# A change to a kernel

A Trainium2 kernel in Tile for eight cores. Each change is traced through the code before it is run; then its result is given, and at the end why.

## The inputs

From the reference program:

~~~python
D_MODEL = 1024
BATCH = 1
SEQ = 512
DEPTH = 2
N_MIXERS = 2
N_A = (DEPTH + 1) // 2
N_B = DEPTH // 2
D_FF = 2816
LRU_WIDTH = D_MODEL
LRU_HEADS = 16
LRU_HEAD_DIM = LRU_WIDTH // LRU_HEADS
LRU_C = 8.0
CONV_WIDTH = 4
SG_WIDTH = D_MODEL
SG_HEADS = 8
SG_HEAD_DIM = SG_WIDTH // SG_HEADS
CHUNK = 128
NORM_EPS = 1e-6
kernel_name = "hybrid_rglru_chunked_gmlp_macaron"
_drawn_inputs = setup_float32
def setup_float32(seed: int = 0) -> dict:
    key = jax.random.key(0)
    ks = jax.random.split(key, 32)
    f32 = jnp.float32
    def nrm(k, shape, fan_in):
        return jax.random.normal(k, shape, f32) * (fan_in ** -0.5)
    def gain(k, shape):
        return 1.0 + 0.05 * jax.random.normal(k, shape, f32)
    def small(k, shape):
        return 0.01 * jax.random.normal(k, shape, f32)
    x = jax.random.normal(ks[0], (BATCH, SEQ, D_MODEL), f32)
    a0 = jax.random.uniform(ks[14], (N_A, LRU_WIDTH), f32, 0.9, 0.999)
    p0 = a0 ** (1.0 / LRU_C)
    rec_lambda = jnp.log(p0) - jnp.log1p(-p0)
    return {
        "x": x,
        "ffn1_norm": gain(ks[1], (DEPTH, D_MODEL)),
        "ffn1_w_in": nrm(ks[2], (DEPTH, D_MODEL, 2 * D_FF), D_MODEL),
        "ffn1_w_out": nrm(ks[3], (DEPTH, D_FF, D_MODEL), D_FF),
        "mix_norm": gain(ks[4], (DEPTH, D_MODEL)),
        "ffn2_norm": gain(ks[5], (DEPTH, D_MODEL)),
        "ffn2_w_in": nrm(ks[6], (DEPTH, D_MODEL, 2 * D_FF), D_MODEL),
        "ffn2_w_out": nrm(ks[7], (DEPTH, D_FF, D_MODEL), D_FF),
        "rec_w_in": nrm(ks[8], (N_A, D_MODEL, 2 * LRU_WIDTH), D_MODEL),
        "rec_conv_w": nrm(ks[9], (N_A, CONV_WIDTH, LRU_WIDTH), CONV_WIDTH),
        "rec_conv_b": small(ks[10], (N_A, LRU_WIDTH)),
        "rec_gate_a_w": nrm(ks[11], (N_A, LRU_HEADS, LRU_HEAD_DIM, LRU_HEAD_DIM), LRU_HEAD_DIM),
        "rec_gate_a_b": small(ks[12], (N_A, LRU_HEADS, LRU_HEAD_DIM)),
        "rec_gate_x_w": nrm(ks[13], (N_A, LRU_HEADS, LRU_HEAD_DIM, LRU_HEAD_DIM), LRU_HEAD_DIM),
        "rec_gate_x_b": small(ks[15], (N_A, LRU_HEADS, LRU_HEAD_DIM)),
        "rec_lambda": rec_lambda,
        "rec_w_out": nrm(ks[16], (N_A, LRU_WIDTH, D_MODEL), LRU_WIDTH),
        "sg_w_in": nrm(ks[17], (N_B, D_MODEL, 2 * SG_WIDTH), D_MODEL),
        "sg_v_norm": gain(ks[18], (N_B, SG_WIDTH)),
        "sg_w_s": nrm(ks[19], (N_B, SG_HEADS, CHUNK, CHUNK), CHUNK),
        "sg_b_s": 1.0 + 0.1 * jax.random.normal(ks[20], (N_B, SG_HEADS, CHUNK), f32),
        "sg_w_out": nrm(ks[21], (N_B, SG_WIDTH, D_MODEL), SG_WIDTH),
        "final_norm": gain(ks[22], (D_MODEL,)),
    }
def setup_float32(seed=0):
    import zlib
    import numpy as np
    out = dict(_drawn_inputs(seed))
    spreads = {}
    factors = {'rec_gate_a_b': 48.25, 'rec_gate_x_b': 32.603, 'sg_v_norm': 3.62}
    for name, (base, spread) in spreads.items():
        noise = np.random.default_rng([zlib.crc32(name.encode()), seed]).standard_normal(out[name].shape)
        drawn = base * np.exp(spread * noise) if base else spread * noise
        out[name] = __import__('jax').numpy.asarray(drawn.astype(out[name].dtype))
    for name, factor in factors.items():
        out[name] = (out[name] * factor).astype(out[name].dtype)
    return out
def setup_inputs():
    return {k: jnp.asarray(v).astype(jnp.bfloat16) for k, v in setup_float32(0).items()}
~~~

## The kernel

This version passes the check below. Parts that the changes do not touch are left out, as marked.

~~~python
from concourse import mybir
import concourse.bass as bass
from concourse.masks import make_identity
BF = mybir.dt.bfloat16
F32 = mybir.dt.float32
I32 = mybir.dt.int32
ALU = mybir.AluOpType
ACTF = mybir.ActivationFunctionType
AX = mybir.AxisListType
NCH = 4
T = 128
D = 1024
KT = 8
FF = 352
EPS = 1e-6
NS = 6
MAGIC = 1597463007.0
GROUP = [list(range(8))]
ALL = ("core_a", "core_b", "hbm")
def input_shard_spec():
    return {
        "ffn1_w_out": (None, ALL, None),
        "ffn2_w_out": (None, ALL, None),
        "rec_conv_w": (None, None, ALL),
        "rec_conv_b": (None, ALL),
        "rec_gate_a_w": (None, ALL, None, None),
        "rec_gate_a_b": (None, ALL, None),
        "rec_gate_x_w": (None, ALL, None, None),
        "rec_gate_x_b": (None, ALL, None),
        "rec_lambda": (None, ALL),
        "rec_w_out": (None, ALL, None),
        "sg_v_norm": (None, ALL),
        "sg_w_s": (None, ALL, None, None),
        "sg_b_s": (None, ALL, None),
        "sg_w_out": (None, ALL, None),
    }
class Buf:
    def __init__(self, pool, tag, shape, dt, bufs):
        self.pool, self.tag, self.shape, self.dt, self.bufs = pool, tag, shape, dt, bufs
# ... lines 40 to 44 left out
class Op:
    __slots__ = ("eng", "dur", "fn", "deps", "lat", "key", "bufs", "end", "n", "succ", "ready", "idx", "tail")
class Plan:
    SAME = {"PE": 0.0, "ACT": 0.13, "DVE": 0.13, "POOL": 0.06, "SP": 0.0}
    def __init__(self):
        self.ops = []
    def op(self, eng, dur, fn, deps=(), bufs=(), lat=0.0, c=0, bonus=0.0):
        o = Op()
        o.eng, o.dur, o.fn, o.lat = eng, dur, fn, lat
        o.deps = [d for d in deps if d is not None]
        o.bufs = list(bufs)
        for b in o.bufs:
            b.users += 1
        o.key = bonus - 5.0 * c
        o.end = None
        o.succ = []
        o.idx = len(self.ops)
        self.ops.append(o)
        return o
    def _delay(self, a, b):
        if a.eng == b.eng and a.lat == 0.0:
            return self.SAME[a.eng]
        return 0.2 + a.lat
    def run(self):
        for o in self.ops:
            o.n = len(o.deps)
            o.ready = 0.0
            for d in o.deps:
                d.succ.append(o)
        for o in reversed(self.ops):
            o.tail = o.dur + max([self._delay(o, s) + s.tail for s in o.succ], default=0.0)
        cand = [o for o in self.ops if o.n == 0]
        free = {e: 0.0 for e in self.SAME}
        slots = {}
        left = {}
        releases = []
        now = 0.0
        done = 0
        events = []
        while done < len(self.ops):
            for r in [r for r in releases if r[0] <= now + 1e-9]:
                slots[r[1]] -= 1
                releases.remove(r)
            progressed = True
            while progressed:
                progressed = False
                for e in free:
                    if free[e] > now + 1e-9:
                        continue
                    best = None
                    for o in cand:
                        if o.eng != e or o.ready > now + 1e-9:
                            continue
                        need = {}
                        for b in o.bufs:
                            if not b.taken:
                                need[b.tag] = need.get(b.tag, 0) + 1
                        lim = {b.tag: b.bufs for b in o.bufs}
                        if any(slots.get(t, 0) + k > lim[t] for t, k in need.items()):
                            continue
                        if best is None or o.tail + o.key > best.tail + best.key:
                            best = o
                    if best is None:
                        continue
                    o = best
                    cand.remove(o)
                    for b in o.bufs:
                        if not b.taken:
                            b.taken = True
                            slots[b.tag] = slots.get(b.tag, 0) + 1
                            b.t = b.pool.tile(b.shape, b.dt, name=b.tag, tag=b.tag, bufs=b.bufs)
                            left[id(b)] = b.users
                    o.fn()
                    o.end = now + o.dur
                    free[e] = o.end
                    for b in o.bufs:
                        left[id(b)] -= 1
                        if left[id(b)] == 0:
                            releases.append((o.end + 0.2, b.tag))
                            events.append(o.end + 0.2)
                    events.append(o.end)
                    for s in o.succ:
                        s.n -= 1
                        t = o.end + self._delay(o, s)
                        s.ready = max(s.ready, t)
                        if s.n == 0:
                            cand.append(s)
                            events.append(s.ready)
                    done += 1
                    progressed = True
            later = [t for t in events if t > now + 1e-9]
            if not later:
                assert done == len(self.ops), "schedule stuck"
                break
            now = min(later)
            events = later
        return max(o.end + o.lat for o in self.ops)
# ... lines 142 to 168 stand in the diff
        win[key] = wp.tile([128, KT, 2, 384], BF, name=f"wi_{key}")
        wout[key] = wp.tile([128, 3, D], BF, name=f"wo_{key}")
    for key in ("rec", "sg"):
        mwin[key] = wp.tile([128, KT, 2, 128], BF, name=f"mwi_{key}")
        mwout[key] = wp.tile([128, D], BF, name=f"mwo_{key}")
# ... lines 174 to 242 stand in the diff
    dve.memset(epst[:], 0.0)
    hi = 1.02519989013671875e-3
    dve.memset(epst[0:1, :], hi)
    dve.memset(epst[32:33, :], EPS * D - hi)
    gw = wp.tile([128, 256], BF, name="gw")
    dve.memset(gw[:], 0.0)
    one1 = wp.tile([1, 128], BF, name="one1")
    dve.memset(one1[:], 1.0)
    rbuf = wp.tile([128, 3 + NCH * T], BF, name="rbuf")
    dve.memset(rbuf[:, 0:3], 0.0)
# ... lines 253 to 259 stand in the diff
    wsm = wp.tile([128, 128], BF, name="wsm")
    wsT = wp.tile([128, 128], BF, name="wsT")
    cdiag = wp.tile([128, 4, 128], BF, name="cdiag")
    adst = [[wp.tile([128, 8, 128], BF, name=f"ad{s}_{c}") for c in range(NCH)] for s in range(2)]
    gdst = [[wp.tile([128, 8, 128], BF, name=f"gd{s}_{c}") for c in range(NCH)] for s in range(2)]
    odst = [gdst[(NS - 1) % 2][c][:].rearrange("p r f -> p (r f)") for c in range(NCH)]
    sdst = [wp.tile([128, 8], F32, name=f"sd_{c}") for c in range(NCH)]
    def ad(s, c):
        return adst[s % 2][c]
# ... lines 269 to 287 stand in the diff
            cc.wait_inc(sem, inc, acquire=[dst_ap])
        def rsqrt(v, dep, p, n, c, bonus, vbufs):
            cost = 0.065 + n / 960.0
            y = B("rsy0" + str(n), [p, n], I32, 3)
            o = P.op("DVE", cost, lambda: dve.tensor_scalar(y[:], v().bitcast(I32), -0.5, MAGIC, ALU.mult, ALU.add),
                     [dep], [y] + vbufs, c=c, bonus=bonus)
            yap = lambda y=y: y[:].bitcast(F32)
            yb = y
            for it in range(2):
                t, t2, yn = (B(f"rs{q}{it}_{n}", [p, n], F32, 3) for q in "abc")
                o = P.op("DVE", cost, lambda t=t, yap=yap: dve.tensor_tensor(t[:], yap(), yap(), ALU.mult),
                         [o], [t, yb], c=c, bonus=bonus)
                o = P.op("DVE", cost, lambda t=t, t2=t2: dve.scalar_tensor_tensor(t2[:], t[:], -0.5, v(), ALU.mult, ALU.mult),
                         [o], [t, t2] + vbufs, c=c, bonus=bonus)
                o = P.op("DVE", cost, lambda t2=t2, yn=yn, yap=yap: dve.scalar_tensor_tensor(
                    yn[:], t2[:], 1.5, yap(), ALU.add, ALU.mult), [o], [t2, yn, yb], c=c, bonus=bonus)
                yb = yn
                yap = lambda yn=yn: yn[:]
            return yb, o
        wm = PB("y", [128, 512])
        P.op("PE", 3.5, lambda: [pe.matmul(wm[:], warm[:, 0:128], warm[:], start=True, stop=True) for _ in range(8)], [], [wm], bonus=1000)
        np1 = PB("m", [128, 16], BF)
        o = P.op("PE", 0.1, lambda: pe.transpose(np1[:], n1[:], ident[0:16, 0:16]), [], [np1], bonus=900)
# ... lines 311 to 362 stand in the diff
        osp = P.op("ACT", 2.8, rec_params, [p_ready])
        def rec_params2():
            dve.tensor_scalar(sp2[:], sp2[:], 2.0, None, ALU.mult)
            dve.tensor_scalar(hb[:, 0:1], col("ba"), 0.5, None, ALU.mult)
            dve.tensor_scalar(hb[:, 1:2], col("bx"), 0.5, None, ALU.mult)
            for i in range(2):
                for h in range(2):
                    dve.tensor_copy(gw[h * 64:(h + 1) * 64, i * 128 + h * 64:i * 128 + (h + 1) * 64],
                                    gwr[h * 64:(h + 1) * 64, i, :])
# ... lines 372 to 378 stand in the diff
        o = P.op("PE", 0.1, lambda: pe.transpose(wsp[:], wsm[:], ident[:]), [o], [wsp])
        def sgp():
            dve.tensor_copy(wsT[:], wsp[:])
# ... lines 382 to 389 stand in the diff
            evs = []
            for half in range(2):
                y = PB("y", [128, 4, 128])
                def mm(half=half, y=y):
# ... lines 394 to 401 stand in the diff
                    act_.activation(yv[:, half * 4:(half + 1) * 4], y[:].rearrange("p m (s t) -> p m s t", s=8),
                                    ACTF.Copy, scale=scale)
                evs.append(P.op("ACT", 0.48, ev, [o], [y, ysend], c=c, bonus=2))
            return P.op("POOL", 0.1, lambda: send(ysend[:], ad(s, c)[:], rearrange="R p S f -> S p R f"),
                        evs, [ysend], lat=1.5, c=c, bonus=20)
        def in_proj(s, c, deps, w, gu, m, ps, sl):
            def mm():
                for k in range(KT):
                    pe.matmul(sl(ps), w[:, k, gu, m * 128:(m + 1) * 128], rhs(s, c, k), start=(k == 0), stop=(k == KT - 1))
            return P.op("PE", KT * 0.067, mm, deps, [ps], c=c)
        def ffn(s, c, key, scale, deps):
            w = win[key]
            g = PB("g", [128, 3, 128])
            u = PB("u", [128, 3, 128])
            og = [in_proj(s, c, deps, w, 0, m, g, lambda ps, m=m: ps[:, m, :]) for m in range(3)]
            ou = [in_proj(s, c, deps + og, w, 1, m, u, lambda ps, m=m: ps[:, m, :]) for m in range(3)]
            sg = B("sgt", [128, 3, 128], F32, 2)
            a = B("act", [128, 3, 128], BF, 2)
            o = P.op("ACT", 0.4, lambda: act_.activation(sg[:], g[:], ACTF.Silu), og, [g, sg], c=c)
            o = P.op("DVE", 0.47, lambda: dve.tensor_tensor(a[:], sg[:], u[:], ALU.mult), [o] + ou, [sg, u, a], c=c, bonus=2)
            return out_proj(s, c, o, a, lambda k: a[:, k, :], wout[key], 3, scale)
        def gelu2(ps, sl, dep, nm, odt, c):
            x2, z, z2, th = (B(nm + q, [128, T]) for q in ("x2", "z", "z2", "th"))
            g2 = B(nm + "g2", [128, T], odt)
            o = P.op("ACT", 0.16, lambda: act_.activation(x2[:], sl(ps), ACTF.Square), [dep], [ps, x2], c=c)
            o = P.op("ACT", 0.2, lambda: act_.activation(z[:], x2[:], ACTF.Copy, scale=0.044715, bias=1.0), [o], [x2, z], c=c)
            o = P.op("DVE", 0.2, lambda: dve.tensor_tensor(z2[:], z[:], sl(ps), ALU.mult), [o], [z, z2, ps], c=c)
            o = P.op("ACT", 0.2, lambda: act_.activation(th[:], z2[:], ACTF.Tanh, scale=0.7978845608028654), [o], [z2, th], c=c)
            o = P.op("DVE", 0.2, lambda: dve.scalar_tensor_tensor(g2[:], th[:], 1.0, sl(ps), ALU.add, ALU.mult), [o], [th, ps, g2], c=c)
            return g2, o
        scan_dep = [None]
        def rec(s, c, deps):
            w = mwin["rec"]
            ps = PB("g", [128, 2, 128])
            opr = in_proj(s, c, deps, w, 1, 0, ps, lambda p: p[:, 1, :])
            opy = in_proj(s, c, deps + [opr], w, 0, 0, ps, lambda p: p[:, 0, :])
            off = 3 + c * T
            o = P.op("ACT", 0.16, lambda: act_.activation(rbuf[:, off:off + T], ps[:, 1, :], ACTF.Copy), [opr], [ps], c=c)
            gp = PB("u", [128, 3, 128])
            def conv():
                for j in range(4):
                    b = off - 3 + j
                    pe.matmul(gp[:, 2, :], cdiag[:, j, :], rbuf[:, b:b + T], start=(j == 0), stop=(j == 3))
            o = P.op("PE", 0.27, conv, [o, rec_ready], [gp], c=c, bonus=5)
            rcb = B("rcb", [128, T], BF)
            orc = P.op("ACT", 0.16, lambda: act_.activation(rcb[:], gp[:, 2, :], ACTF.Identity, bias=col("conv_b")), [o], [gp, rcb], c=c)
            def gates():
                for i in range(2):
                    pe.matmul(gp[:, i, :], gw[:, i * 128:(i + 1) * 128], rcb[:], start=True, stop=True)
            ogt = P.op("PE", 0.14, gates, [orc], [gp, rcb], c=c, bonus=5)
            ta, tx, tp, tpc, r1a, r1, av, y0, tx1, m1 = (B(q, [128, T]) for q in ("ta", "tx", "tp", "tpc", "r1a", "r1", "av", "qy0", "tx1", "m1"))
            o = P.op("ACT", 0.16, lambda: act_.activation(ta[:], gp[:, 0, :], ACTF.Tanh, bias=hb[:, 0:1], scale=0.5), [ogt], [gp, ta], c=c, bonus=2)
            otp = P.op("ACT", 0.2, lambda: act_.activation(tp[:], ta[:], ACTF.Tanh, bias=sp2[:], scale=sp2[:]), [o], [ta, tp], c=c, bonus=2)
            otx = P.op("ACT", 0.16, lambda: act_.activation(tx[:], gp[:, 1, :], ACTF.Tanh, bias=hb[:, 1:2], scale=0.5), [ogt], [gp, tx], c=c)
            o = P.op("POOL", 0.27, lambda: pool.tensor_scalar(tx1[:], tx[:], 1.0, None, ALU.add), [otx], [tx, tx1], c=c)
            om1 = P.op("POOL", 0.4, lambda: pool.tensor_tensor(m1[:], tx1[:], rcb[:], ALU.mult), [o], [tx1, m1, rcb], c=c)
            otc = P.op("DVE", 0.14, lambda: dve.tensor_scalar(tpc[:], tp[:], 0.0, None, ALU.max), [otp], [tp, tpc], c=c)
            o = P.op("DVE", 0.14, lambda: dve.tensor_scalar(r1a[:], tpc[:], 1.0, None, ALU.add), [otc], [tpc, r1a], c=c)
            or1 = P.op("DVE", 0.2, lambda: dve.reciprocal(r1[:], r1a[:]), [o], [r1a, r1], c=c)
            oav = P.op("POOL", 0.27, lambda: pool.tensor_scalar(av[:], r1[:], 2.0, -1.0, ALU.mult, ALU.add), [or1], [r1, av], c=c)
            om2 = P.op("DVE", 0.2, lambda: dve.tensor_tensor(m1[:], m1[:], r1[:], ALU.mult), [or1, om1], [r1, m1], c=c)
            y, oy = rsqrt(lambda: tpc[:], otc, 128, T, c, 0, [tpc])
            w1 = B("w1", [128, T])
            bx = B("bx", [128, T])
            o = P.op("DVE", 0.2, lambda: dve.tensor_tensor(w1[:], tpc[:], y[:], ALU.mult), [oy], [tpc, y, w1], c=c)
            o = P.op("DVE", 0.2, lambda: dve.tensor_tensor(bx[:], m1[:], w1[:], ALU.mult), [o, om2], [m1, w1, bx], c=c)
            osc = P.op("DVE", 0.3, lambda: dve.tensor_tensor_scan(
                hscan[c][:], av[:], bx[:], 0.0 if c == 0 else hscan[c - 1][:, T - 1:T], ALU.mult, ALU.add),
                [o, oav, scan_dep[0]], [av, bx], c=c)
            scan_dep[0] = osc
            g2, og = gelu2(ps, lambda p: p[:, 0, :], opy, "ry", F32, c)
            a = B("ract", [128, T], BF)
            o = P.op("DVE", 0.2, lambda: dve.scalar_tensor_tensor(a[:], g2[:], 0.5, hscan[c][:], ALU.mult, ALU.mult), [osc, og], [g2, a], c=c)
            return out_proj(s, c, o, a, lambda k: a[:], mwout["rec"], 1, 1.0)
        def sgm(s, c, deps):
            w = mwin["sg"]
            ps = PB("g", [128, 2, 128])
            opv = in_proj(s, c, deps, w, 1, 0, ps, lambda p: p[:, 1, :])
            opu = in_proj(s, c, deps + [opv], w, 0, 0, ps, lambda p: p[:, 0, :])
            vt, ov = gelu2(ps, lambda p: p[:, 1, :], opv, "sv", BF, c)
            v2 = PB("u", [128, 128], BF)
            ot = P.op("PE", 0.1, lambda: pe.transpose(v2[:], vt[:], ident[:]), [ov], [vt, v2], c=c, bonus=5)
            junk, st, ms = B("sjunk", [128, T]), B("st", [128, 1]), B("sms", [128, 1])
            o = P.op("ACT", 0.2, lambda: act_.activation(junk[:], v2[:], ACTF.Square, scale=0.5 / 32.0, accum_out=st[:]), [ot], [v2, junk, st], c=c)
            o = P.op("POOL", 0.1, lambda: send(st[:], sdst[c][:], repeat="R p f -> S p (R f)"), [o], [st], lat=1.3, c=c, bonus=20)
            u2, ou = gelu2(ps, lambda p: p[:, 0, :], opu, "ry", F32, c)
            o = P.op("DVE", 0.1, lambda: dve.tensor_reduce(ms[:], sdst[c][:], AX.X, ALU.add), [o], [ms], c=c)
            ms2 = B("sms2", [128, 1])
            o = P.op("DVE", 0.07, lambda: dve.tensor_scalar(ms2[:], ms[:], EPS, None, ALU.add), [o], [ms, ms2], c=c)
            rstd, o = rsqrt(lambda: ms2[:], o, 128, 1, c, 0, [ms2])
            vn = B("svn", [128, T], BF)
            o = P.op("DVE", 0.2, lambda: dve.scalar_tensor_tensor(vn[:], v2[:], rstd[:], gvh[:], ALU.mult, ALU.mult), [o, sg_ready], [v2, rstd, vn], c=c)
            sps = PB("m", [128, 128])
            def spat():
                pe.matmul(sps[:], one1[:], bs[:], start=True, stop=False)
                pe.matmul(sps[:], vn[:], wsT[:], start=False, stop=True)
            o = P.op("PE", 0.15, spat, [o], [sps, vn], c=c, bonus=5)
            a = B("ract", [128, T], BF)
            o = P.op("DVE", 0.2, lambda: dve.scalar_tensor_tensor(a[:], u2[:], 0.5, sps[:], ALU.mult, ALU.mult), [o, ou], [u2, sps, a], c=c)
            return out_proj(s, c, o, a, lambda k: a[:], mwout["sg"], 1, 1.0)
        def owner(s, c, gname, gl, dep):
            bn = 8
            d = ad(s, c)
            t1, t2, t3 = B("t1", [128, 4, 128], BF), B("t2", [128, 2, 128]), B("t3", [128, 128])
            h = hown[c]
            o = P.op("DVE", 0.335, lambda: dve.tensor_tensor(t1[:], d[:, 0:4], d[:, 4:8], ALU.add), [dep], [t1], c=c, bonus=bn)
            o = P.op("DVE", 0.335, lambda: dve.tensor_tensor(t2[:], t1[:, 0:2], t1[:, 2:4], ALU.add), [o], [t1, t2], c=c, bonus=bn)
# ... lines 509 to 520 stand in the diff
            def nmm():
                pe.matmul(nps[:], ones[:], epst[:], start=True, stop=False)
                for k in range(KT):
                    pe.matmul(nps[:], ones[:], sq[:, k, :], start=False, stop=(k == KT - 1))
            o = P.op("PE", 0.3, nmm, [osq], [nps, sq], c=c, bonus=bn + 10)
            rstd, o = rsqrt(lambda: nps[:], o, 128, 16, c, bn, [nps])
            hn = B("hnsend", [128, KT, 16], BF, 3)
            o = P.op("DVE", 0.2, lambda: dve.tensor_tensor(
                hn[:], hg[:], rstd[:].unsqueeze(1).broadcast_to([128, KT, 16]), ALU.mult), [o, ohg], [hn, hg, rstd], c=c, bonus=bn)
            return P.op("POOL", 0.1, lambda: send(hn[:].rearrange("p k t -> p (k t)"), gd(s, c)[:], repeat="R p f -> S p R f"),
                        [o], [hn], lat=1.5, c=c, bonus=20)
        def final(c, sq, osq, hg, ohg):
            bn = 8
            nps = PB("m", [16, 1])
            def nmm():
                pe.matmul(nps[:], epst[:], ones[:, 0:1], start=True, stop=False)
                for k in range(KT):
                    pe.matmul(nps[:], sq[:, k, :], ones[:, 0:1], start=False, stop=(k == KT - 1))
            o = P.op("PE", 0.3, nmm, [osq], [nps, sq], c=c, bonus=bn + 10)
            rstd, o = rsqrt(lambda: nps[:], o, 16, 1, c, bn, [nps])
            op = PB("m", [16, D], BF)
            def tr():
                for k in range(KT):
                    pe.transpose(op[:, k * 128:(k + 1) * 128], hg[:, k, :], ident[:])
            ot = P.op("PE", 0.55, tr, [ohg], [op, hg], c=c, bonus=bn + 10)
            ob = B("ob", [16, D], BF)
            oa = P.op("DVE", 0.55, lambda: dve.tensor_scalar(ob[:, 0:512], op[:, 0:512], rstd[:], None, ALU.mult), [o, ot], [op, ob, rstd], c=c, bonus=bn)
# ... lines 548 to 557 stand in the diff
            o = ffn(2, c, "f20", 0.5, [o, wl["f20"]])
            o = owner(2, c, "ffn1_norm", 1, o)
            o = ffn(3, c, "f11", 0.5, [o, wl["f11"]])
            o = owner(3, c, "mix_norm", 1, o)
            o = sgm(4, c, [o, wl["sg"]])
            o = owner(4, c, "ffn2_norm", 1, o)
            o = ffn(5, c, "f21", 0.5, [o, wl["f21"]])
            owner(5, c, "final_norm", 0, o)
        P.run()
~~~

## The check

Each version is built for the chip and then run in the instruction-level simulator with its race detector on. The run must end, and the outputs must be finite and agree with the reference within bounds. A version can fail by a data race, a semaphore race, a deadlock, NaN or inf, wrong values, a read of memory that it has not written, or a refusal by the build. The simulator fills memory that was never written with NaN and refuses most reads of bytes that still belong to an earlier tile. Tile gives a tile its slot at its first write; tiles of one tag take their slots in the order in which the code first writes them, while other ready work may be reordered; a deadlock over slots is found when the kernel is built. The race detector takes semaphore waits and drains, with what follows from them, as order. Queue order serves between TensorE's matmuls and transposes, except in the row-tile case below; on another engine it does not order a compute instruction's write after an earlier compute instruction's read, whatever the distance. It also counts as data races, when nothing orders them, two engines on one PSUM bank and 32-partition quadrant, reads included; two matmuls from different row tiles of one tiling mode into one bank and quadrant; and two Pool instructions in which different Q7 cores both read or both write the same 16 partitions, the cores being counted from each operand's start partition. A wait on an engine's compute instruction covers its earlier compute instructions. Most reads of SBUF or PSUM bytes last written under another tensor's name are refused, padding included.

## Change 1, to the kernel above

~~~diff
--- before.py
+++ after.py
@@ -142,27 +142,31 @@
 def kernel(tc, ins, outs):
     nc = tc.nc
     out = outs[0]
-    pid = nc.partition_id()
+    pid = nc.sync.partition_id()
+    pid_act = nc.scalar.partition_id()
     with (
         tc.sbuf_pool(name="wt", bufs=1) as wp,
         tc.sbuf_pool(name="wk", bufs=1) as wk,
         tc.psum_pool(name="ps", bufs=1) as pp,
         tc.manual_schedule(),
     ):
-        build(tc, nc, ins, out, pid, wp, wk, pp)
-def build(tc, nc, ins, out, pid, wp, wk, pp):
+        build(tc, nc, ins, out, pid, pid_act, wp, wk, pp)
+def build(tc, nc, ins, out, pid, pid_act, wp, wk, pp):
     act_, dve, pe, pool, sp = nc.scalar, nc.vector, nc.tensor, nc.gpsimd, nc.sync
-    xs = [wp.tile([128, D], BF, name=f"x{c}") for c in range(NCH)]
-    hn0 = [wp.tile([128, KT, T], BF, name=f"hn0_{c}") for c in range(NCH)]
+    x0 = wp.tile([128, D], BF, name="x0")
+    hn0 = wp.tile([128, KT, T], BF, name="hn0")
     n1 = wp.tile([16, 128], BF, name="n1")
-    pr = wp.tile([56, 128], BF, name="pr")
+    prA = wp.tile([24, 128], BF, name="prA")
+    prB = wp.tile([24, 128], BF, name="prB")
     xown = wp.tile([64, D], BF, name="xown")
     warm = wp.tile([128, 512], BF, name="warm")
     dummy = wp.tile([128, 1], F32, name="dummy")
     dve.memset(warm[:], 0.0)
     dve.memset(dummy[:], 0.0)
-    sp.dma_start(out=xs[0][:], in_=ins["x"][0, 0:T, :])
+    sp.dma_start(out=x0[:], in_=ins["x"][0, 0:T, :])
     act_.dma_start(out=n1[:], in_=ins["ffn1_norm"].rearrange("l (k p) -> (l k) p", p=128))
+    for c in range(NCH):
+        act_.dma_start(out=xown[c * 16:(c + 1) * 16, :], in_=ins["x"][0, bass.ds(pid_act * 16 + c * T, 16), :])
     act_.activation(dummy[:], dummy[:], ACTF.Silu)
     win, wout, mwin, mwout = {}, {}, {}, {}
     for key in ("f10", "f20", "f11", "f21"):
@@ -174,69 +178,47 @@
     ident = wp.tile([128, 128], BF, name="ident")
     make_identity(nc, ident[:])
     for key in ("f10", "f20", "f11", "f21"):
-        e = dve if key == "f10" else pool
-        e.memset(win[key][:, :, :, FF:384], 0.0)
-        e.memset(wout[key][96:128, 2, :], 0.0)
-    def load_in(key, wi, l, gu, hh):
+        dve.memset(win[key][:, :, :, FF:384], 0.0)
+    paced = []
+    def load(out, in_, pace=True):
+        d = sp.dma_start(out=out, in_=in_)
+        if pace:
+            if len(paced) >= 2:
+                tc.add_manual_dep(d.ins, paced[-2].ins.name, mybir.DependencyInfo(
+                    mybir.DependencyClass.Sync, mybir.DependencyReason.DATA), reason="pace")
+            paced.append(d)
+    def load_in(key, wi, l, gu, hh, pace=True):
         src = wi[l].rearrange("(k p) f -> p k f", p=128)
-        sp.dma_start(
-            out=win[key][:, hh * 4:(hh + 1) * 4, gu, 0:FF],
-            in_=src[:, hh * 4:(hh + 1) * 4, bass.ds(pid * FF + gu * 2816, FF)],
-        )
-    def load_out(key, wo, l):
-        sp.dma_start(out=wout[key][:, 0:2, :], in_=wo[l, 0:256, :].rearrange("(k p) d -> p k d", p=128))
-        sp.dma_start(out=wout[key][0:96, 2, :], in_=wo[l, 256:352, :])
+        load(win[key][:, hh * 4:(hh + 1) * 4, gu, 0:FF],
+             src[:, hh * 4:(hh + 1) * 4, bass.ds(pid * FF + gu * 2816, FF)], pace)
+    def load_out(key, wo, l, pace=True):
+        load(wout[key][:, 0:2, :], wo[l, 0:256, :].rearrange("(k p) d -> p k d", p=128), pace)
+        load(wout[key][0:96, 2, :], wo[l, 256:352, :], pace)
     def load_mix(key, wi, wo):
         src = wi[0].rearrange("(k p) f -> p k f", p=128)
         for gu in range(2):
-            sp.dma_start(out=mwin[key][:, :, gu, :], in_=src[:, :, bass.ds(pid * 128 + gu * 1024, 128)])
-        sp.dma_start(out=mwout[key][:], in_=wo[0])
-    def load_ffn(key, wi, wo, l):
+            load(mwin[key][:, :, gu, :], src[:, :, bass.ds(pid * 128 + gu * 1024, 128)])
+        load(mwout[key][:], wo[0])
+    def load_ffn(key, wi, wo, l, pace=True):
         for gu in range(2):
             for hh in range(2):
-                load_in(key, wi, l, gu, hh)
-        load_out(key, wo, l)
+                load_in(key, wi, l, gu, hh, pace)
+        load_out(key, wo, l, pace)
     w1i, w1o, w2i, w2o = ins["ffn1_w_in"], ins["ffn1_w_out"], ins["ffn2_w_in"], ins["ffn2_w_out"]
-    for gu in range(2):
-        for hh in range(2):
-            load_in("f10", w1i, 0, gu, hh)
-    sp.dma_start(out=xs[1][:], in_=ins["x"][0, T:2 * T, :])
-    load_out("f10", w1o, 0)
-    for c in range(2, NCH):
-        sp.dma_start(out=xs[c][:], in_=ins["x"][0, c * T:(c + 1) * T, :])
+    load_ffn("f10", w1i, w1o, 0, False)
     load_mix("rec", ins["rec_w_in"], ins["rec_w_out"])
+    load(prB[0:16, :], ins["ffn2_norm"].rearrange("l (k p) -> (l k) p", p=128))
+    load(prB[16:24, :], ins["final_norm"].rearrange("(k p) -> k p", p=128))
     load_ffn("f20", w2i, w2o, 0)
     load_ffn("f11", w1i, w1o, 1)
     load_mix("sg", ins["sg_w_in"], ins["sg_w_out"])
-    load_ffn("f21", w2i, w2o, 1)
-    for c in range(NCH):
-        pool.dma_start(out=xown[c * 16:(c + 1) * 16, :], in_=ins["x"][0, bass.ds(pid * 16 + c * T, 16), :])
-    NROW = {}
-    row = 0
-    for nm, src in (
-        ("mix_norm", ins["mix_norm"].rearrange("l (k p) -> (l k) p", p=128)),
-        ("ffn2_norm", ins["ffn2_norm"].rearrange("l (k p) -> (l k) p", p=128)),
-        ("final_norm", ins["final_norm"].rearrange("(k p) -> k p", p=128)),
-        ("conv_w", ins["rec_conv_w"][0]),
-        ("conv_b", ins["rec_conv_b"][:, :]),
-        ("lam", ins["rec_lambda"][:, :]),
-        ("ba", ins["rec_gate_a_b"].rearrange("o h d -> o (h d)")),
-        ("bx", ins["rec_gate_x_b"].rearrange("o h d -> o (h d)")),
-    ):
-        n = src.shape[0]
-        act_.dma_start(out=pr[row:row + n, :], in_=src)
-        NROW[nm] = row
-        row += n
-    nrow = row
-    gwr = wp.tile([128, 2, 64], BF, name="gwr")
-    for i, nm in enumerate(("rec_gate_a_w", "rec_gate_x_w")):
-        pool.dma_start(out=gwr[:, i, :], in_=ins[nm][0].rearrange("h i j -> (h i) j"))
     wsraw = wp.tile([128, 128], BF, name="wsraw")
     bs = wp.tile([1, 128], BF, name="bs")
     gv = wp.tile([128, 128], BF, name="gv")
-    sp.dma_start(out=wsraw[:], in_=ins["sg_w_s"][0, 0])
-    sp.dma_start(out=bs[:], in_=ins["sg_b_s"][0])
-    sp.dma_start(out=gv[:], in_=ins["sg_v_norm"][0:1, :].broadcast_to([128, 128]))
+    load(wsraw[:], ins["sg_w_s"][0, 0])
+    load(bs[:], ins["sg_b_s"][0])
+    load(gv[:], ins["sg_v_norm"][0:1, :].broadcast_to([128, 128]))
+    load_ffn("f21", w2i, w2o, 1)
     ones = wp.tile([128, 128], BF, name="ones")
     dve.memset(ones[:], 1.0 / D)
     epst = wp.tile([128, 16], BF, name="epst")
@@ -253,7 +235,8 @@
     hscan = [wp.tile([128, T], F32, name=f"hs{c}") for c in range(NCH)]
     hown = [wp.tile([128, KT, 16], F32, name=f"h{c}") for c in range(NCH)]
     n1t = wp.tile([128, 16], F32, name="n1t")
-    pt = wp.tile([128, 56], F32, name="pt")
+    pta = wp.tile([128, 24], F32, name="pta")
+    ptb = wp.tile([128, 24], F32, name="ptb")
     sp2 = wp.tile([128, 1], F32, name="sp2")
     hb = wp.tile([128, 2], F32, name="hb")
     gvh = wp.tile([128, 128], F32, name="gvh")
@@ -269,19 +252,36 @@
     def gd(s, c):
         return gdst[s % 2][c]
     shared = [t[:] for ts in adst + gdst + [sdst] for t in ts]
-    with tc.collective(replica_groups=GROUP, shared_outs=shared, sems=2 * NS * NCH + NCH) as cc:
+    with tc.collective(replica_groups=GROUP, shared_outs=shared, sems=2 * NS * NCH + 2 * NCH) as cc:
         sems = list(cc.sems)
+        NROW = {"ffn1_norm": (n1t, 0), "ffn2_norm": (ptb, 0), "final_norm": (ptb, 16)}
+        row = 0
+        for nm, src in (
+            ("mix_norm", ins["mix_norm"].rearrange("l (k p) -> (l k) p", p=128)),
+            ("conv_w", ins["rec_conv_w"][0]),
+            ("conv_b", ins["rec_conv_b"][:, :]),
+            ("lam", ins["rec_lambda"][:, :]),
+            ("ba", ins["rec_gate_a_b"].rearrange("o h d -> o (h d)")),
+            ("bx", ins["rec_gate_x_b"].rearrange("o h d -> o (h d)")),
+        ):
+            n = src.shape[0]
+            pool.dma_start(out=prA[row:row + n, :], in_=src)
+            NROW[nm] = (pta, row)
+            row += n
+        gwr = wp.tile([128, 2, 64], BF, name="gwr")
+        for i, nm in enumerate(("rec_gate_a_w", "rec_gate_x_w")):
+            pool.dma_start(out=gwr[:, i, :], in_=ins[nm][0].rearrange("h i j -> (h i) j"))
         P = Plan()
         def B(tag, shape, dt=F32, bufs=2):
             return Buf(wk, tag, shape, dt, bufs)
         def PB(tag, shape, dt=F32, bufs=2):
             return Buf(pp, tag, shape, dt, bufs)
         def col(nm, i=0):
-            r = NROW[nm] + i
-            return pt[:, r:r + 1]
+            t, r = NROW[nm]
+            return t[:, r + i:r + i + 1]
         def cols8(nm, l=0):
-            t, r = (n1t, 8 * l) if nm == "ffn1_norm" else (pt, NROW[nm] + 8 * l)
-            return t[:, r:r + 8]
+            t, r = NROW[nm]
+            return t[:, r + 8 * l:r + 8 * l + 8]
         def send(src_ap, dst_ap, **kw):
             sem = sems.pop()
             inc = cc.remote_dma_broadcast_einops(dst_ap, src_ap, remote_sem=sem, **kw)
@@ -311,52 +311,50 @@
         ops_n1 = P.op("DVE", 0.1, lambda: dve.tensor_copy(n1t[:], np1[:]), [o], [np1], bonus=900)
         def load_op(t):
             return P.op("SP", 0.0, lambda: None, [], lat=t, bonus=1000)
+        ld = load_op(3.2)
+        junk = B("junk0", [128, D], BF, 1)
+        ss, v = B("ss0", [128, 1], F32, 1), B("v0", [128, 1], F32, 1)
+        dg = B("dg", [128, 128], BF, 1)
+        bn = 50
+        o = P.op("ACT", 0.95, lambda: act_.activation(
+            junk[:], x0[:], ACTF.Square, scale=1.0 / 32.0, accum_out=ss[:]), [ld], [junk, ss], bonus=bn)
+        o = P.op("DVE", 0.07, lambda: dve.tensor_scalar(v[:], ss[:], EPS, None, ALU.add), [o], [ss, v], bonus=bn)
+        rs, o = rsqrt(lambda: v[:], o, 128, 1, 0, bn, [v])
+        o = P.op("DVE", 0.2, lambda: dve.tensor_scalar(dg[:], ident[:], rs[:], None, ALU.mult), [o], [dg, rs], bonus=bn)
         hn_ready = []
-        for c in range(NCH):
-            ld = load_op([3.2, 8.0, 10.0, 10.8][c])
-            junk = B("junk0", [128, D], BF, 1)
-            ss = B("ss0", [128, 1], F32, 2)
-            v = B("v0", [128, 1], F32, 2)
-            dg = B("dg", [128, 128], BF, 2)
-            bonus = 20
-            o = P.op("ACT", 0.95, lambda c=c, junk=junk, ss=ss: act_.activation(
-                junk[:], xs[c][:], ACTF.Square, scale=1.0 / 32.0, accum_out=ss[:]), [ld], [junk, ss], c=c, bonus=bonus)
-            o = P.op("DVE", 0.07, lambda ss=ss, v=v: dve.tensor_scalar(v[:], ss[:], EPS, None, ALU.add), [o], [ss, v], c=c, bonus=bonus)
-            rs, o = rsqrt(lambda v=v: v[:], o, 128, 1, c, bonus, [v])
-            o = P.op("DVE", 0.2, lambda dg=dg, rs=rs: dve.tensor_scalar(dg[:], ident[:], rs[:], None, ALU.mult), [o], [dg, rs], c=c, bonus=bonus)
-            done = []
-            for half in range(2):
-                xp = PB("y", [128, 4, 128])
-                def mm(xp=xp, half=half, c=c, dg=dg):
+        for half in range(2):
+            xp = PB("y", [128, 4, 128])
+            def mm(xp=xp, half=half):
+                for k in range(4):
+                    kk = half * 4 + k
+                    pe.matmul(xp[:, k, :], x0[:, kk * 128:(kk + 1) * 128], dg[:], start=True, stop=True)
+            om = P.op("PE", 0.3, mm, [o], [xp, dg], bonus=bn)
+            if half == 0:
+                oe = P.op("DVE", 0.6, lambda xp=xp: dve.tensor_tensor(
+                    hn0[:, 0:4, :], xp[:], n1t[:, 0:4].unsqueeze(2).broadcast_to([128, 4, 128]), ALU.mult),
+                    [om, ops_n1], [xp], bonus=bn)
+            else:
+                def ev(xp=xp):
                     for k in range(4):
-                        kk = half * 4 + k
-                        pe.matmul(xp[:, k, :], xs[c][:, kk * 128:(kk + 1) * 128], dg[:], start=True, stop=True)
-                om = P.op("PE", 0.3, mm, [o], [xp, dg], c=c, bonus=bonus)
-                if half == 0:
-                    oe = P.op("DVE", 0.6, lambda xp=xp, c=c: dve.tensor_tensor(
-                        hn0[c][:, 0:4, :], xp[:], n1t[:, 0:4].unsqueeze(2).broadcast_to([128, 4, 128]), ALU.mult),
-                        [om, ops_n1], [xp], c=c, bonus=bonus)
-                else:
-                    def ev(xp=xp, c=c):
-                        for k in range(4):
-                            act_.activation(hn0[c][:, 4 + k, :], xp[:, k, :], ACTF.Copy, scale=n1t[:, 4 + k:5 + k])
-                    oe = P.op("ACT", 0.65, ev, [om, ops_n1], [xp], c=c, bonus=bonus)
-                done.append(oe)
-            hn_ready.append(done)
-        ld = load_op(6.0)
+                        act_.activation(hn0[:, 4 + k, :], xp[:, k, :], ACTF.Copy, scale=n1t[:, 4 + k:5 + k])
+                oe = P.op("ACT", 0.65, ev, [om, ops_n1], [xp], bonus=bn)
+            hn_ready.append(oe)
+        ld = load_op(4.2)
         xo = PB("m", [128, KT, 64], BF)
         def xot():
             for k in range(KT):
                 pe.transpose(xo[:, k, :], xown[:, k * 128:(k + 1) * 128], ident[0:64, 0:64])
-        o = P.op("PE", 0.5, xot, [ld], [xo], bonus=0)
+        o = P.op("PE", 0.5, xot, [ld], [xo], bonus=30)
         res_ready = [
-            P.op("DVE", 0.2, lambda c=c: dve.tensor_copy(hown[c][:], xo[:, :, c * 16:(c + 1) * 16]), [o], [xo], bonus=0)
+            P.op("DVE", 0.2, lambda c=c: dve.tensor_copy(hown[c][:], xo[:, :, c * 16:(c + 1) * 16]), [o], [xo], bonus=30, c=(c - 1) % 4)
             for c in range(NCH)
         ]
-        ld = load_op(9.0)
-        prp = PB("m", [128, 56], BF)
-        o = P.op("PE", 0.1, lambda: pe.transpose(prp[:, 0:nrow], pr[0:nrow, :], ident[0:nrow, 0:nrow]), [ld], [prp], bonus=10)
-        p_ready = P.op("DVE", 0.12, lambda: dve.tensor_copy(pt[:, 0:nrow], prp[:, 0:nrow]), [o], [prp], bonus=10)
+        def params(raw, dst, n, t):
+            prp = PB("m", [128, 24], BF)
+            o = P.op("PE", 0.1, lambda: pe.transpose(prp[:, 0:n], raw[0:n, :], ident[0:n, 0:n]), [load_op(t)], [prp], bonus=10)
+            return P.op("DVE", 0.12, lambda: dve.tensor_copy(dst[:, 0:n], prp[:, 0:n]), [o], [prp], bonus=10)
+        p_ready = params(prA, pta, row, 9.0)
+        pB_ready = params(prB, ptb, 24, 18.0)
         def rec_params():
             act_.activation(sp2[:], col("lam"), ACTF.Softplus, scale=-1.0)
             act_.activation(dummy[:], dummy[:], ACTF.Silu)
@@ -372,7 +370,7 @@
             for j in range(4):
                 dve.tensor_scalar(cdiag[:, j, :], ident[:], col("conv_w", j), None, ALU.mult)
         rec_ready = P.op("DVE", 1.5, rec_params2, [osp])
-        ld = load_op(40.0)
+        ld = load_op(43.0)
         o = P.op("POOL", 0.4, lambda: pool.affine_select(
             out=wsm[:], in_=wsraw[:], pattern=[[-1, 128]], compare_op=ALU.is_ge, fill=0.0, base=0, channel_multiplier=1), [ld])
         wsp = PB("m", [128, 128], BF)
@@ -382,8 +380,8 @@
             dve.tensor_scalar(gvh[:], gv[:], 0.5, None, ALU.mult)
         sg_ready = P.op("DVE", 0.4, sgp, [o], [wsp])
         def rhs(s, c, k):
-            if s == 0:
-                return hn0[c][:, k, :]
+            if s == 0 and c == 0:
+                return hn0[:, k, :]
             return gd(s - 1, c)[:].rearrange("p r (k t) -> p k r t", k=KT)[:, k]
         def out_proj(s, c, dep, a, acts, w, nk, scale):
             ysend = B("ysend", [128, 8, 128], BF, 3)
@@ -394,8 +392,9 @@
                     for m in range(4):
                         mo = (half * 4 + m) * 128
                         for k in range(nk):
-                            lhsT = w[:, k, mo:mo + 128] if nk > 1 else w[:, mo:mo + 128]
-                            pe.matmul(y[:, m, :], lhsT, acts(k), start=(k == 0), stop=(k == nk - 1))
+                            r = 96 if k == 2 else 128
+                            lhsT = w[0:r, k, mo:mo + 128] if nk > 1 else w[:, mo:mo + 128]
+                            pe.matmul(y[:, m, :], lhsT, acts(k)[0:r], start=(k == 0), stop=(k == nk - 1))
                 o = P.op("PE", 4 * nk * 0.067, mm, [dep], [y, a], c=c)
                 def ev(half=half, y=y):
                     yv = ysend[:].rearrange("p s (m t) -> p m s t", m=KT)
@@ -509,12 +508,17 @@
             o = P.op("DVE", 0.2, lambda: dve.tensor_tensor(t3[:], t2[:, 0], t2[:, 1], ALU.add), [o], [t2, t3], c=c, bonus=bn)
             hf = h[:].rearrange("p k t -> p (k t)")
             oh = P.op("DVE", 0.2, lambda: dve.tensor_tensor(hf, hf, t3[:], ALU.add), [o, res_ready[c]], [t3], c=c, bonus=bn)
+            return norm(s, c, gname, gl, oh)
+        def norm(s, c, gname, gl, oh):
+            bn = 8
+            h = hown[c]
             sq = B("hsq", [128, KT, 16], BF)
             osq = P.op("ACT", 0.2, lambda: act_.activation(sq[:], h[:], ACTF.Square), [oh], [sq], c=c, bonus=bn)
             last = s == NS - 1
             hg = B("hgl" if last else "hg", [128, KT, 16], BF if last else F32)
+            gready = {"ffn1_norm": ops_n1, "mix_norm": p_ready}.get(gname, pB_ready)
             ohg = P.op("POOL", 0.41, lambda: pool.tensor_tensor(
-                hg[:], h[:], cols8(gname, gl).unsqueeze(2).broadcast_to([128, KT, 16]), ALU.mult), [oh, p_ready], [hg], c=c, bonus=bn)
+                hg[:], h[:], cols8(gname, gl).unsqueeze(2).broadcast_to([128, KT, 16]), ALU.mult), [oh, gready], [hg], c=c, bonus=bn)
             if last:
                 return final(c, sq, osq, hg, ohg)
             nps = PB("m", [128, 16])
@@ -548,10 +552,11 @@
             oc = P.op("ACT", 0.5, lambda: act_.activation(ob[:, 512:D], op[:, 512:D], ACTF.Copy, scale=rstd[:]), [o, ot], [op, ob, rstd], c=c, bonus=bn)
             o = P.op("POOL", 0.1, lambda: send(ob[:], odst[c], repeat="R t d -> S (R t) d"), [oa, oc], [ob], lat=1.5, c=c, bonus=20)
             return P.op("SP", 0.5, lambda: sp.dma_start(out=out[0, c * T:(c + 1) * T, :], in_=odst[c]), [o], lat=2.0, c=c)
-        wload = {"f10": 7.0, "rec": 13.0, "f20": 19.0, "f11": 25.0, "sg": 28.0, "f21": 34.0}
+        wload = {"f10": 7.0, "rec": 16.0, "f20": 26.0, "f11": 36.0, "sg": 42.0, "f21": 55.0}
         wl = {k: load_op(v) for k, v in wload.items()}
         for c in range(NCH):
-            o = ffn(0, c, "f10", 0.5, hn_ready[c] + [wl["f10"]])
+            o = hn_ready if c == 0 else [norm(-1, c, "ffn1_norm", 0, res_ready[c])]
+            o = ffn(0, c, "f10", 0.5, o + [wl["f10"]])
             o = owner(0, c, "mix_norm", 0, o)
             o = rec(1, c, [o, wl["rec"]])
             o = owner(1, c, "ffn2_norm", 0, o)
~~~

### Trace

1. Hunks in order.
- `pid` becomes an SP value, and `pid_act` an ACT value.
- `xs[4]`/`hn0[4]` become single tiles; `pr` splits into `prA`/`prB`.
- The `xown` loads move from Pool to ACT.
- The padding memsets all go to DVE, and the `wout` padding memset is gone.
- Weight loads go through `load`, paced by a manual dependency on the load two back.
- `pt` splits into `pta`/`ptb`.
- Collective semaphores become `2 * NS * NCH + 2 * NCH`; the parameter loads move inside the collective; `NROW` holds (tile, row).
- Only chunk 0 is normalised on every core. Chunks 1 to 3 use `norm(-1, c, ...)` and a broadcast.
- `out_proj` contracts 96 rows at k == 2.
- `owner` is split into `owner` and `norm`; `gready` is chosen by gain name; the planning times change.

2. Registers. The `pid` readers are `load_in` and `load_mix`, both issued through `sp.dma_start` in `load`. The `pid_act` reader is `act_.dma_start(out=xown[...])`. The old Pool reader is gone, so each value is used on the engine that owns it. For core 7 and c=3 the offset is 112+384=496, so rows 496 to 511 are read, inside SEQ=512. The destinations are partitions 0–15, 16–31, 32–47 and 48–63, which are disjoint.

3. Does pacing turn an edge backwards? `tc.add_manual_dep(d.ins, paced[-2].ins.name, ...)` names the new DMA as the instruction and an older one by name. `issue_after` describes its edges as going to the earlier instruction from each later one, so the new load waits for the older one. The first two paced loads get no edge, the third waits on the first, and the last `f21` load waits on the load two before it. The unpaced `f10` loads are not in the list. Every wait is on an earlier DMA of the same queue into a tile that is never recycled, and output DMAs come only from `P.run()`. No cycle forms.

4. Is unwritten `wout` read? The loads write `[:, 0:2]` and `[0:96, 2]`, and partitions 96–127 of block 2 stay NaN. The reader is now `w[0:r, k, mo:mo+128]` with `r = 96 if k == 2`, against `acts(k)[0:r]`. With nk=3, k=0 and k=1 use 128 rows and k=2 uses 96. With nk=1, k is only 0, so r=128 and `a[:][0:128]` is whole. The dropped rows of `a` came from zero columns of `win`, so the sum is unchanged. All three matmuls start at row 0, so no second row-tile position enters the bank. `start` at k=0 writes all 128 output partitions, and M stays 128.

5. `win` padding: `dve.memset(win[key][:, :, :, FF:384], 0.0)` covers columns 352–383, and the DMA covers 0–351. All four keys are still written before `in_proj` reads m=2.

6. Parameter rows. `prA` takes mix_norm 16 (rows 0–15), conv_w 4 (16–19), conv_b 20, lam 21, ba 22 and bx 23, so row ends at 24, the height of the tile. `prB` takes 16+8=24. `params` transposes `raw[0:24]` with `ident[0:24, 0:24]` into a [128, 24] BF PSUM tile of matching dtype, an even count of 2-byte elements at unit step, which the Trainium skill's PSUM page says lands in place. `cols8("ffn2_norm", 1)` gives `ptb[:, 8:16]`, final gives `ptb[:, 16:24]`, and `cols8("mix_norm", 1)` gives `pta[:, 8:16]`. `ffn1_norm` l=1 gives `n1t[:, 8:16]`. The readers wait on the right writer through `gready`; `rec` reaches `pta` through `rec_params`, which depends on `p_ready`.

7. Late binding: the chunk 0 lambdas close over `junk`, `ss`, `v`, `dg` and `rs` in `build` and run only in `P.run()`. Is any of them rebound? `{k: load_op(v) for k, v in wload.items()}` has its own scope in Python 3. `junk, st, ms` belong to `sgm`. The loop-dependent `xp` and `half` are bound as defaults. No rebinding exists.

8. Chunk 0 data: `hn0[:, 0:4]` is written by DVE from one `y` tile, and `hn0[:, 4:8]` by ACT from the other `y` tile. Two live tiles never share a bank, so DVE and ACT do not collide. `hn_ready` holds both ops, and `ffn(0, 0)` depends on both plus `wl["f10"]`.

9. `norm(-1, c)` for c=1..3. `hown[c]` is filled by `res_ready[c]` from `xo`, where column c*16+t is token pid*16+t of chunk c. `sq`, `nps`, `rsqrt` and `hn` follow the form used for later stages: ones/D sums to a mean, `epst` adds EPS, and the gain is `n1t[:, 0:8]`. The send goes to `gd(-1, c)`, and -1 % 2 is 1 in Python, so the destination is `gdst[1][c]`. `rhs(0, c, k)` for c≠0 reads `gd(-1, c)`, the same tile, in order r*16+t. Chunk 0 takes `hn0` and never reads the unfilled `gdst[1][0]`. Writer and reader agree.

10. Is `gdst[1][c]` overwritten early? The next write is the s=1 send from any owner. That owner needs `ad(1, c)` from every core, and each core sends it after its `rec`, which follows its own s=0 `in_proj`: the silu and the DVE product wait on both PE groups, then come `out_proj`, the send, the owner and the broadcast. Every s=0 reader is therefore behind a semaphore chain. In the same way `hown[c]` is read by ACT and Pool in `norm(-1)`. The DVE update in `owner(0, c)` comes after the data those reads produced has gone round, since `hn` depends on both `o` and `ohg`.

11. Semaphores: `out_proj` sends 24, norms of s=0..4 send 20, final sends 4, `sgm` 4 and `norm(-1)` 3, which makes 55. Allocated: 48+8=56. One is never incremented or waited on, so `sems.pop()` cannot run dry. No printed line requires every one to be used.

12. Can the slot plan stick? The tags `hsq` and `hg` have 2 slots and now serve three early chunks. `hsq` is released by `nmm`, which needs only an `m` bank; that bank is released by `rsqrt`, which needs no `hg`. So a chunk holding `hsq` always moves on, and a chunk holding only `hg` later gets its `hsq`. On `m`, `xo`, `prp` and `wsp` are each drained by DVE ops with no further tile. PE may stall on `prB`, but SP reaches that load without help from PE.

13. Space: three `x` tiles and three `hn0` tiles of 2 KiB per partition each disappear, and nothing large is added. The PSUM tags are unchanged: y, m, g and u at two each make 8 banks.

14. Weighing. No fault was found. The riskiest new access is the early remote write into `gdst[1][c]`, closed by `return gdst[s % 2][c]` together with the `ad(1, c)` round that precedes the next write. What remains open is the spare semaphore and the builder's handling of Pool loads inside the collective. The forecast is a pass.

Verdict before the run: it passes the check (chance of passing: 80 in 100).

### Result

The version passed the check.

## Why change 1 passed

A near version read memory that it had not written, or went out of bounds:

~~~text
concourse.bass_interp.WorkerFailure: Worker process crashed during simulation: 1 (exit code 1), 3 (exit code 1), 4 (exit code 1), 5 (exit code 1), 6 (exit code 1), 7 (exit code 1)
Worker 1 raised RuntimeError: Attempt to read data for sbuf tensor wo_f10_127 (id: 15) accessed memory that's partially uninitialized
(The other workers' errors are in this exception's `raised`, and on stderr.)
~~~

From that version to this one:

~~~diff
--- before.py
+++ after.py
@@ -393,6 +393,7 @@
                         mo = (half * 4 + m) * 128
                         for k in range(nk):
-                            lhsT = w[:, k, mo:mo + 128] if nk > 1 else w[:, mo:mo + 128]
-                            pe.matmul(y[:, m, :], lhsT, acts(k), start=(k == 0), stop=(k == nk - 1))
+                            r = 96 if k == 2 else 128
+                            lhsT = w[0:r, k, mo:mo + 128] if nk > 1 else w[:, mo:mo + 128]
+                            pe.matmul(y[:, m, :], lhsT, acts(k)[0:r], start=(k == 0), stop=(k == nk - 1))
                 o = P.op("PE", 4 * nk * 0.067, mm, [dep], [y, a], c=c)
                 def ev(half=half, y=y):
@@ -568,3 +569,3 @@
             o = ffn(5, c, "f21", 0.5, [o, wl["f21"]])
             owner(5, c, "final_norm", 0, o)
-        print("makespan", P.run())
+        P.run()
~~~

The easiest place to break was block 2 of each `wout` tile. The change removes `e.memset(wout[key][96:128, 2, :], 0.0)`, and `load_out` writes only `wout[key][:, 0:2, :]` and `wout[key][0:96, 2, :]`. Nothing writes partitions 96 to 127 of that block.

The line that keeps it right is `r = 96 if k == 2 else 128`, used in `w[0:r, k, mo:mo + 128]` and `acts(k)[0:r]`. The third contraction stops at the last written row. No term is lost: `FF` is 352 = 256 + 96, and the dropped rows of `a` come from the `win` columns `FF:384`, which are zeroed.

In the near version the lines were `w[:, k, mo:mo + 128]` and `acts(k)`, so the k == 2 matmul read all 128 rows. Its message names `wo_f10_127` as "partially uninitialized". That is the `wout` tile of `f10`; the message names no reader, but the matmul in `out_proj` is the only instruction in the printed code that reads a `wout` tile. The printed diff holds one other edit, to the call of `P.run()`, which touches no tile.

The deciding rule comes from the check and the message: a plain matmul's read that includes unwritten bytes is refused, even where the other operand is zero. Before the change the removed memset protected the full read. Leftover SBUF bytes under that full read on a chip: not run.

The trace in hindsight. The forecast was right. Step 4 decided it: it set the two `load_out` writes against the read of `w[0:r, k, mo:mo + 128]` and showed that the 32 dropped rows meet zeroed `win` columns.

One clause of step 1 is too broad: only the `prA` and `gwr` loads move inside the collective, while the two `prB` loads go through `load` on SP, before it. The semaphore sum recounts to 24 + 20 + 4 + 4 + 3 = 55 of 48 + 8 = 56, and the rows of `prA` to 16 + 4 + 1 + 1 + 1 + 1 = 24.

The result settles, for the simulator, the two doubts left open in step 14: one spare semaphore is accepted, and so are the Pool loads inside the collective. Step 11 had closed the spare one on the lack of a printed rule. The early broadcast into `gdst[1][c]` also ran without a race.

To carry over. When a change drops the zero fill of a padded weight tile, compare the rows its DMAs write with the rows each matmul reads. Then check that the rows left out contribute zero.
